# MLA rotary queries: the first eight heads transposed by the block-transpose and DRAM exchange instead of the tensor engine, with a new slot order in the rotary query tile

A Trainium2 kernel in Tile, reviewed for correctness before it was run.

## The reference

~~~python
import math
import jax, jax.numpy as jnp
from jax import lax
import numpy as np
D_MODEL = 2048
BATCH = 1
SEQ = 256
DEPTH = 2
N_MIXERS = 4
ROPE_THETA = 500000.0
ROT_FRACTION = 4
NORM_EPS = 1e-6
NEG_INF = -1e30
Q_BLOCK = 128
MOBA_HEADS = D_MODEL // 128
MOBA_HEAD_DIM = 128
MOBA_BLOCK = 256
MOBA_TOPK = 3
MOBA_Q_CHUNK = 32
MLA_HEADS = D_MODEL // 128
MLA_Q_RANK = D_MODEL // 4
MLA_KV_RANK = D_MODEL // 4
MLA_NOPE_DIM = 128
MLA_ROPE_DIM = 64
MLA_V_DIM = 128
SWA_HEADS = D_MODEL // 64
SWA_KV_HEADS = SWA_HEADS // 8
SWA_HEAD_DIM = 64
SWA_WINDOW = 128
DIFF_HEADS = D_MODEL // 256
DIFF_HEAD_DIM = 128
D_FF = ((8 * D_MODEL // 3 + 255) // 256) * 256
CONV_WIDTH = 3
kernel_name = 'hybrid_moba_mla_swa_diff_convffn'
F32 = jnp.float32
def _n_layers_of(m):
    return (DEPTH - m + N_MIXERS - 1) // N_MIXERS
def rms_norm(x, g):
    xf = x.astype(F32)
    y = xf * lax.rsqrt(jnp.mean(xf * xf, axis=-1, keepdims=True) + NORM_EPS)
    return (y * g.astype(F32)).astype(x.dtype)
def rope(x, pos, rot_dim):
    half = rot_dim // 2
    inv = ROPE_THETA ** (-jnp.arange(half, dtype=F32) / half)
    ang = pos.astype(F32)[:, None] * inv[None, :]
    cos = jnp.cos(ang)[None, :, None, :]
    sin = jnp.sin(ang)[None, :, None, :]
    xr = x[..., :rot_dim].astype(F32)
    x1, x2 = xr[..., :half], xr[..., half:]
    rot = jnp.concatenate([x1 * cos - x2 * sin, x2 * cos + x1 * sin], axis=-1).astype(x.dtype)
    return jnp.concatenate([rot, x[..., rot_dim:]], axis=-1)
def sweep_query_blocks(fn, arrays, block):
    B, S = arrays[0].shape[:2]
    nq = S // block
    blocks = tuple(jnp.moveaxis(a.reshape((B, nq, block) + a.shape[2:]), 1, 0) for a in arrays)
    out = lax.map(lambda xs: fn(xs[0], *xs[1]), (jnp.arange(nq), blocks))
    return jnp.moveaxis(out, 0, 1).reshape((B, S) + out.shape[3:])
def moba_attention(h, pos, wq, wk, wv, gq, gk, wo):
    B, S, _ = h.shape
    H, dh, BLK, QC = MOBA_HEADS, MOBA_HEAD_DIM, MOBA_BLOCK, MOBA_Q_CHUNK
    rot = dh // ROT_FRACTION
    q = rope(rms_norm((h @ wq).reshape(B, S, H, dh), gq), pos, rot)
    k = rope(rms_norm((h @ wk).reshape(B, S, H, dh), gk), pos, rot)
    v = (h @ wv).reshape(B, S, H, dh)
    pad = (-S) % BLK
    q, k, v = (jnp.pad(a, ((0, 0), (0, pad), (0, 0), (0, 0))) for a in (q, k, v))
    nb = (S + pad) // BLK
    topk = min(MOBA_TOPK, nb)
    kb = k.reshape(B, nb, BLK, H, dh).transpose(0, 3, 1, 2, 4)
    vb = v.reshape(B, nb, BLK, H, dh).transpose(0, 3, 1, 2, 4)
    k_mean = jnp.mean(kb.astype(F32), axis=3).astype(k.dtype)
    scale = dh ** -0.5
    b_idx = jnp.arange(B)[:, None, None, None]
    h_idx = jnp.arange(H)[None, :, None, None]
    blk_ids = jnp.arange(nb)
    key_off = jnp.arange(BLK)
    def chunk(c, qc):
        q_pos = c * QC + jnp.arange(QC)
        own = (c * QC) // BLK
        gate = jnp.einsum('bqhd,bhnd->bhqn', qc, k_mean).astype(F32)
        gate = jnp.where(blk_ids < own, gate, NEG_INF)
        _, idx = lax.top_k(gate, topk)
        valid = idx < own
        k_sel = kb[b_idx, h_idx, idx]
        v_sel = vb[b_idx, h_idx, idx]
        s_sel = jnp.einsum('bqhd,bhqnkd->bhqnk', qc, k_sel).astype(F32) * scale
        s_sel = jnp.where(valid[..., None], s_sel, NEG_INF).reshape(B, H, QC, topk * BLK)
        k_own = lax.dynamic_index_in_dim(kb, own, axis=2, keepdims=False)
        v_own = lax.dynamic_index_in_dim(vb, own, axis=2, keepdims=False)
        s_own = jnp.einsum('bqhd,bhkd->bhqk', qc, k_own).astype(F32) * scale
        s_own = jnp.where(own * BLK + key_off[None, :] <= q_pos[:, None], s_own, NEG_INF)
        p = jax.nn.softmax(jnp.concatenate([s_sel, s_own], axis=-1), axis=-1).astype(v.dtype)
        p_sel = p[..., :topk * BLK].reshape(B, H, QC, topk, BLK)
        p_own = p[..., topk * BLK:]
        return (jnp.einsum('bhqnk,bhqnkd->bqhd', p_sel, v_sel)
                + jnp.einsum('bhqk,bhkd->bqhd', p_own, v_own))
    o = sweep_query_blocks(chunk, (q,), QC)[:, :S]
    return o.reshape(B, S, H * dh) @ wo
def mla_attention(h, pos, wq_a, g_qa, wq_b, wkv_a, g_kva, wkv_b, g_qn, g_kn, g_qr, g_kr, wo):
    B, S, _ = h.shape
    H, NOPE, RD, VD = MLA_HEADS, MLA_NOPE_DIM, MLA_ROPE_DIM, MLA_V_DIM
    cq = rms_norm(h @ wq_a, g_qa)
    q = (cq @ wq_b).reshape(B, S, H, NOPE + RD)
    q_nope = rms_norm(q[..., :NOPE], g_qn)
    q_rope = rope(rms_norm(q[..., NOPE:], g_qr), pos, RD)
    kv_a = h @ wkv_a
    ckv = rms_norm(kv_a[..., :MLA_KV_RANK], g_kva)
    k_rope = rope(rms_norm(kv_a[..., MLA_KV_RANK:], g_kr)[:, :, None, :], pos, RD)[:, :, 0]
    kv = (ckv @ wkv_b).reshape(B, S, H, NOPE + VD)
    k_nope = rms_norm(kv[..., :NOPE], g_kn)
    v = kv[..., NOPE:]
    scale = (NOPE + RD) ** -0.5
    def block(i, qn, qr):
        q_pos = i * Q_BLOCK + jnp.arange(Q_BLOCK)
        s = (jnp.einsum('bqhd,bkhd->bhqk', qn, k_nope)
             + jnp.einsum('bqhr,bkr->bhqk', qr, k_rope)).astype(F32) * scale
        s = jnp.where(pos[None, :] <= q_pos[:, None], s, NEG_INF)
        p = jax.nn.softmax(s, axis=-1).astype(v.dtype)
        return jnp.einsum('bhqk,bkhd->bqhd', p, v)
    o = sweep_query_blocks(block, (q_nope, q_rope), Q_BLOCK)
    return o.reshape(B, S, H * VD) @ wo
def swa_attention(h, pos, wq, wk, wv, gq, gk, sinks, wo):
    B, S, _ = h.shape
    HQ, HKV, dh, W = SWA_HEADS, SWA_KV_HEADS, SWA_HEAD_DIM, SWA_WINDOW
    G = HQ // HKV
    rot = dh // ROT_FRACTION
    q = rope(rms_norm((h @ wq).reshape(B, S, HQ, dh), gq), pos, rot)
    k = rope(rms_norm((h @ wk).reshape(B, S, HKV, dh), gk), pos, rot)
    v = (h @ wv).reshape(B, S, HKV, dh)
    nb = S // W
    qb = q.reshape(B, nb, W, HKV, G, dh)
    def with_prev(a):
        ab = a.reshape(B, nb, W, HKV, dh)
        prev = jnp.pad(ab, ((0, 0), (1, 0), (0, 0), (0, 0), (0, 0)))[:, :nb]
        return jnp.concatenate([prev, ab], axis=2)
    kk, vv = with_prev(k), with_prev(v)
    s = jnp.einsum('bnqkgd,bnjkd->bnkgqj', qb, kk).astype(F32) * dh ** -0.5
    qi = jnp.arange(W)[:, None]
    kj = jnp.arange(2 * W)[None, :]
    dist = qi + W - kj
    band = (dist >= 0) & (dist < W)
    valid = band[None] & ((kj >= W)[None] | (jnp.arange(nb) > 0)[:, None, None])
    s = jnp.where(valid[None, :, None, None], s, NEG_INF)
    sink = jnp.broadcast_to(sinks.astype(F32).reshape(1, 1, HKV, G, 1, 1), s.shape[:-1] + (1,))
    p = jax.nn.softmax(jnp.concatenate([s, sink], axis=-1), axis=-1)[..., :2 * W].astype(v.dtype)
    o = jnp.einsum('bnkgqj,bnjkd->bnqkgd', p, vv).reshape(B, S, HQ * dh)
    return o @ wo
def diff_attention(h, pos, wq, wk, wv, gq, gk, lq1, lk1, lq2, lk2, g_sub, wo, lambda_init):
    B, S, _ = h.shape
    H, dh = DIFF_HEADS, DIFF_HEAD_DIM
    rot = dh // ROT_FRACTION
    def qk(w, g):
        a = rms_norm((h @ w).reshape(B, S, H * 2, dh), g)
        return rope(a, pos, rot).reshape(B, S, H, 2, dh)
    q = qk(wq, gq)
    k = qk(wk, gk)
    v = (h @ wv).reshape(B, S, H, 2 * dh)
    lam = (jnp.exp(jnp.sum(lq1.astype(F32) * lk1.astype(F32)))
           - jnp.exp(jnp.sum(lq2.astype(F32) * lk2.astype(F32))) + lambda_init)
    scale = dh ** -0.5
    def block(i, qb):
        q_pos = i * Q_BLOCK + jnp.arange(Q_BLOCK)
        s = jnp.einsum('bqhcd,bkhcd->bhcqk', qb, k).astype(F32) * scale
        s = jnp.where(pos[None, :] <= q_pos[:, None], s, NEG_INF)
        p = jax.nn.softmax(s, axis=-1)
        a = (p[:, :, 0] - lam * p[:, :, 1]).astype(v.dtype)
        return jnp.einsum('bhqk,bkhe->bqhe', a, v)
    o = sweep_query_blocks(block, (q,), Q_BLOCK)
    o = rms_norm(o, g_sub) * (1.0 - lambda_init)
    return o.reshape(B, S, H * 2 * dh) @ wo
def conv_glu_ffn(h, w_gate, w_up, conv_w, conv_b, w_down):
    g = h @ w_gate
    g = lax.conv_general_dilated(
        g, conv_w[:, None, :].astype(g.dtype), window_strides=(1,),
        padding=[(CONV_WIDTH - 1, 0)], dimension_numbers=('NWC', 'WIO', 'NWC'),
        feature_group_count=g.shape[-1]) + conv_b.astype(g.dtype)
    return (jax.nn.silu(g) * (h @ w_up)) @ w_down
def setup_inputs(seed: int = 0) -> dict:
    key = jax.random.key(seed)
    ks = iter(jax.random.split(key, 64))
    D = D_MODEL
    nA, nB, nC, nD = (_n_layers_of(m) for m in range(N_MIXERS))
    out_s = (2 * DEPTH) ** -0.5
    def w(shape, fan_in, scale=1.0):
        return jax.random.normal(next(ks), shape, F32) * (scale * fan_in ** -0.5)
    def gain(shape):
        return 1.0 + 0.02 * jax.random.normal(next(ks), shape, F32)
    def small(shape, s):
        return s * jax.random.normal(next(ks), shape, F32)
    inp = {}
    inp['x'] = jax.random.normal(next(ks), (BATCH, SEQ, D), F32)
    inp['attn_norm'] = gain((DEPTH, D))
    inp['ffn_norm'] = gain((DEPTH, D))
    ad = MOBA_HEADS * MOBA_HEAD_DIM
    inp['moba_wq'] = w((nA, D, ad), D)
    inp['moba_wk'] = w((nA, D, ad), D)
    inp['moba_wv'] = w((nA, D, ad), D)
    inp['moba_gq'] = gain((nA, MOBA_HEAD_DIM))
    inp['moba_gk'] = gain((nA, MOBA_HEAD_DIM))
    inp['moba_wo'] = w((nA, ad, D), ad, out_s)
    inp['mla_wq_a'] = w((nB, D, MLA_Q_RANK), D)
    inp['mla_g_qa'] = gain((nB, MLA_Q_RANK))
    inp['mla_wq_b'] = w((nB, MLA_Q_RANK, MLA_HEADS * (MLA_NOPE_DIM + MLA_ROPE_DIM)), MLA_Q_RANK)
    inp['mla_wkv_a'] = w((nB, D, MLA_KV_RANK + MLA_ROPE_DIM), D)
    inp['mla_g_kva'] = gain((nB, MLA_KV_RANK))
    inp['mla_wkv_b'] = w((nB, MLA_KV_RANK, MLA_HEADS * (MLA_NOPE_DIM + MLA_V_DIM)), MLA_KV_RANK)
    inp['mla_g_qn'] = gain((nB, MLA_NOPE_DIM))
    inp['mla_g_kn'] = gain((nB, MLA_NOPE_DIM))
    inp['mla_g_qr'] = gain((nB, MLA_ROPE_DIM))
    inp['mla_g_kr'] = gain((nB, MLA_ROPE_DIM))
    inp['mla_wo'] = w((nB, MLA_HEADS * MLA_V_DIM, D), MLA_HEADS * MLA_V_DIM, out_s)
    inp['swa_wq'] = w((nC, D, SWA_HEADS * SWA_HEAD_DIM), D)
    inp['swa_wk'] = w((nC, D, SWA_KV_HEADS * SWA_HEAD_DIM), D)
    inp['swa_wv'] = w((nC, D, SWA_KV_HEADS * SWA_HEAD_DIM), D)
    inp['swa_gq'] = gain((nC, SWA_HEAD_DIM))
    inp['swa_gk'] = gain((nC, SWA_HEAD_DIM))
    inp['swa_sinks'] = small((nC, SWA_HEADS), 0.5)
    inp['swa_wo'] = w((nC, SWA_HEADS * SWA_HEAD_DIM, D), SWA_HEADS * SWA_HEAD_DIM, out_s)
    dq = DIFF_HEADS * 2 * DIFF_HEAD_DIM
    inp['diff_wq'] = w((nD, D, dq), D)
    inp['diff_wk'] = w((nD, D, dq), D)
    inp['diff_wv'] = w((nD, D, dq), D)
    inp['diff_gq'] = gain((nD, DIFF_HEAD_DIM))
    inp['diff_gk'] = gain((nD, DIFF_HEAD_DIM))
    inp['diff_lq1'] = small((nD, DIFF_HEAD_DIM), 0.1)
    inp['diff_lk1'] = small((nD, DIFF_HEAD_DIM), 0.1)
    inp['diff_lq2'] = small((nD, DIFF_HEAD_DIM), 0.1)
    inp['diff_lk2'] = small((nD, DIFF_HEAD_DIM), 0.1)
    inp['diff_g_sub'] = gain((nD, 2 * DIFF_HEAD_DIM))
    inp['diff_wo'] = w((nD, dq, D), dq, out_s)
    inp['ffn_w_gate'] = w((DEPTH, D, D_FF), D)
    inp['ffn_w_up'] = w((DEPTH, D, D_FF), D)
    inp['ffn_conv_w'] = w((DEPTH, CONV_WIDTH, D_FF), CONV_WIDTH)
    inp['ffn_conv_b'] = small((DEPTH, D_FF), 0.02)
    inp['ffn_w_down'] = w((DEPTH, D_FF, D), D_FF, out_s)
    return inp
def reference(x, attn_norm, ffn_norm,
              moba_wq, moba_wk, moba_wv, moba_gq, moba_gk, moba_wo,
              mla_wq_a, mla_g_qa, mla_wq_b, mla_wkv_a, mla_g_kva, mla_wkv_b,
              mla_g_qn, mla_g_kn, mla_g_qr, mla_g_kr, mla_wo,
              swa_wq, swa_wk, swa_wv, swa_gq, swa_gk, swa_sinks, swa_wo,
              diff_wq, diff_wk, diff_wv, diff_gq, diff_gk,
              diff_lq1, diff_lk1, diff_lq2, diff_lk2, diff_g_sub, diff_wo,
              ffn_w_gate, ffn_w_up, ffn_conv_w, ffn_conv_b, ffn_w_down):
    pos = jnp.arange(x.shape[1], dtype=jnp.int32)
    for i in range(DEPTH):
        m, j = i % N_MIXERS, i // N_MIXERS
        h = rms_norm(x, attn_norm[i])
        if m == 0:
            y = moba_attention(h, pos, moba_wq[j], moba_wk[j], moba_wv[j],
                               moba_gq[j], moba_gk[j], moba_wo[j])
        elif m == 1:
            y = mla_attention(h, pos, mla_wq_a[j], mla_g_qa[j], mla_wq_b[j], mla_wkv_a[j],
                              mla_g_kva[j], mla_wkv_b[j], mla_g_qn[j], mla_g_kn[j],
                              mla_g_qr[j], mla_g_kr[j], mla_wo[j])
        elif m == 2:
            y = swa_attention(h, pos, swa_wq[j], swa_wk[j], swa_wv[j], swa_gq[j],
                              swa_gk[j], swa_sinks[j], swa_wo[j])
        else:
            lambda_init = 0.8 - 0.6 * math.exp(-0.3 * i)
            y = diff_attention(h, pos, diff_wq[j], diff_wk[j], diff_wv[j], diff_gq[j],
                               diff_gk[j], diff_lq1[j], diff_lk1[j], diff_lq2[j],
                               diff_lk2[j], diff_g_sub[j], diff_wo[j], lambda_init)
        x = x + y
        h = rms_norm(x, ffn_norm[i])
        x = x + conv_glu_ffn(h, ffn_w_gate[i], ffn_w_up[i], ffn_conv_w[i],
                             ffn_conv_b[i], ffn_w_down[i])
    return x
_drawn_inputs = setup_inputs
def setup_inputs(seed=0):
    import zlib
    import numpy as np
    out = dict(_drawn_inputs(seed))
    spreads = {}
    factors = {'attn_norm': 8.0,
     'ffn_norm': 4.728,
     'moba_gq': 8.0,
     'moba_gk': 8.0,
     'mla_g_qa': 8.0,
     'mla_g_kva': 8.0,
     'mla_g_qn': 8.0,
     'mla_g_kn': 8.0,
     'mla_g_qr': 8.0,
     'mla_g_kr': 8.0,
     'ffn_conv_b': 6.89}
    for name, (base, spread) in spreads.items():
        noise = np.random.default_rng([zlib.crc32(name.encode()), seed]).standard_normal(out[name].shape)
        drawn = base * np.exp(spread * noise) if base else spread * noise
        out[name] = __import__('jax').numpy.asarray(drawn.astype(out[name].dtype))
    for name, factor in factors.items():
        out[name] = (out[name] * factor).astype(out[name].dtype)
    return out
~~~

## The kernel before

This version passed the check below.

Parts that the change does not touch are left out, as marked.

~~~python
import math
from contextlib import ExitStack
import numpy as np
import concourse.bass as bass
import concourse.tile as tile
from concourse import mybir
from concourse._compat import with_exitstack
F32 = mybir.dt.float32
F32R = mybir.dt.float32r
BF16 = mybir.dt.bfloat16
AF = mybir.ActivationFunctionType
ALU = mybir.AluOpType
PSUM = bass.MemoryType.PSUM
P = 128
S = 256
D = 2048
NT = S // P
KD = D // P
H = 16
DFF = 5632
NF = DFF // P
EPS = 1e-6
FAR = 1e30
MOBA_SCALE = 128 ** -0.5
MLA_SCALE = 192 ** -0.5
KVN = 288
C_AN, C_FN, C_GQA, C_GKVA, C_GQN, C_GKN, C_CW = 0, 32, 64, 68, 72, 73, 74
C_CB = C_CW + 6 * NF
C_END = C_CB + 2 * NF
T_MC, T_MS, T_LC, T_LS = 0, 64, 128, 256
T_END = 384
G_Q, G_K, G_QR, G_KR = 0, 32, 64, 128
G_END = 192
AHEAD_UNITS = 6
AHEAD_PIECES = 4
SINGLE_UNITS = 8
WO_OPEN = 8
ROOM = 64
BY_TOKEN, BY_FEATURE = (8, 8), (24, 56)
H_START = 8
H_TILES = 0, 4, 16
# ... lines 42 to 48 left out
class Stream:
# ... lines 50 to 56 left out
    def load(self, upto):
        while self.loaded < min(upto, len(self.units)):
            u = self.loaded
            src, k, n = self.units[u]
            t = self.raw_pool.tile([P, 2 * 512], F32, name="raw")
# ... lines 62 to 66 left out
    def begin(self, load_x):
# ... lines 68 to 70 left out
        for u in range(AHEAD_UNITS):
            src, k, n = self.units[u]
            self.raw[u] = t = self.raw_pool.tile([P, 2 * 512], F32, name="raw")
# ... lines 74 to 81 left out
    def split(self, upto):
        while self.split_to < min(upto, len(self.pieces)):
# ... lines 84 to 88 left out
            hi = self.part_pool.tile([P, 512 + ROOM], F32R, name="whi")[:, b : b + max(n, 512)]
            lo = self.part_pool.tile([P, 512 + ROOM], F32R, name="wlo")[:, c : c + max(n, 512)]
# ... lines 91 to 102 left out
def trunk(ctx: ExitStack, tc: tile.TileContext, a, out):
    nc = tc.nc
    const = ctx.enter_context(tc.tile_pool(name="const", bufs=1))
    keep = ctx.enter_context(tc.tile_pool(name="keep", bufs=1))
    raw_pool = ctx.enter_context(tc.tile_pool(name="raw", bufs=AHEAD_UNITS))
    part_pool = ctx.enter_context(tc.tile_pool(name="parts", bufs=AHEAD_PIECES + 1))
    small = ctx.enter_context(tc.tile_pool(name="small", bufs=4))
    ps_acc = ctx.enter_context(tc.tile_pool(name="ps_acc", bufs=4, space=PSUM))
    ps_tp = ctx.enter_context(tc.tile_pool(name="ps_tp", bufs=2, space=PSUM))
    ps_sc = ctx.enter_context(tc.tile_pool(name="ps_sc", bufs=2, space=PSUM))
    dram = ctx.enter_context(tc.tile_pool(name="dram", bufs=2, space=bass.MemoryType.DRAM))
# ... lines 114 to 147 left out
    att_pool = att.enter_context(tc.tile_pool(name="att", bufs=2))
    xT = keep.tile([P, KD, S], F32, name="xT")
    par = const.tile([P, C_END], F32, name="par")
    nc.gpsimd.dma_start(par[:, :C_CW], a["par"][:, :C_CW])
    ones = const.tile([P, 1], F32, name="ones")
    nc.gpsimd.memset(ones, 1.0)
    zeros = const.tile([P, 512], BF16, name="zeros")
    nc.vector.memset(zeros, 0.0)
    idle = ps_sc.tile([P, 512], F32, name="sc")
    for _ in range(12):
        mm(idle, zeros[:, :P], zeros, start=True, stop=True)
    ws.begin(lambda j0, j1: nc.sync.dma_start(xT[:, j0:j1, :], a["xT"][:, j0:j1, :]))
    warm = const.tile([P, 1], F32, name="warm")
    nc.scalar.activation(warm, ones, AF.Square)
    tab = const.tile([P, T_END], F32, name="tab")
    gains = const.tile([P, G_END], F32, name="gains")
    gcol = const.tile([P, 2], F32, name="gcol")
    mtab = att_pool.tile([P, 2, 2 * NT, 32], F32, name="mtab", bufs=1)
# ... lines 166 to 184 left out
    ident = const.tile([P, P], F32, name="ident")
# ... lines 186 to 190 left out
    mhalf = const.tile([P, 64], F32, name="mhalf")
    nc.gpsimd.memset(mhalf, -0.5)
    mask = const.tile([P, 3 * P], F32, name="mask")
# ... lines 194 to 210 left out
    def tok_major(state, lhs, kt, k_last, t_hi, t_lo, n):
        if kt == 0:
            state["acc"] = [ps_acc.tile([P, 512], F32, name="acc") for _ in range(NT)]
# ... lines 214 to 226 left out
    def open_bank(state):
        state["acc"] = ps_acc.tile([P, 512], F32, name="acc")
    def feat_major(state, rhs, k0, k_last, first, t_hi, t_lo, n, half=0):
# ... lines 230 to 233 left out
        for k in range(n // P):
            kt = k0 + k
            w_hi, w_lo = t_hi[:, k * P : (k + 1) * P], t_lo[:, k * P : (k + 1) * P]
            mm(o, w_hi, src[:, kt, :S], start=first and k == 0, stop=False, skip_group_check=True)
            mm(o, w_hi, src[:, kt, S:], start=False, stop=False, skip_group_check=True)
            mm(o, w_lo, src[:, kt, :S], start=False, stop=kt == k_last, skip_group_check=True)
    class Norm:
        def __init__(self, gain_col, spread):
            self.gain_col, self.spread = gain_col, spread
            self.h, self.sq = None, {}
        def high(self, j):
            if self.h is None:
                tiles = []
                for i in range(2):
                    k = H_TILES[i + 1] - H_TILES[i]
                    t = keep.tile([P, k * 2 * S + 64], F32R, name=f"h{i}")
# ... lines 250 to 253 left out
        def low(self, j):
            g = par[:, self.gain_col + j : self.gain_col + j + 1]
            hi, lo = self.h[:, j, :S], self.h[:, j, S:]
            nc.vector.scalar_tensor_tensor(
                lo, xT[:, j, :], g, hi.bitcast(F32), op0=ALU.mult, op1=ALU.subtract
            )
        def scaled(self, j):
            self.high(j)
            self.low(j)
        def square(self, j):
            if j == 0:
                self.acc = small.tile([P, S], F32, name="nacc", bufs=1)
                nc.scalar.activation(self.acc, xT[:, j, :], AF.Square)
            else:
                self.sq[j] = small.tile([P, S], F32, name="nsq", bufs=3)
# ... lines 269 to 282 left out
        def sums(self):
            self.rstd = column_rstd(self.acc, 1.0 / D)
        def rows(self):
            self.rstd_b = spread_rows(self.rstd) if self.spread else None
    def column_rstd(acc, inv_n):
        st = ps_tp.tile([P, 512], F32, name="tp")
        for t in range(NT):
            mm(st[:, t : t + 1], acc[:, t * P : (t + 1) * P], ones, start=True, stop=True)
        ms = small.tile([P, NT], F32, name="ms")
        nc.vector.tensor_scalar(ms, st[:, :NT], inv_n, EPS, op0=ALU.mult, op1=ALU.add)
        r = small.tile([P, NT], F32, name="rstd")
        nc.gpsimd.tensor_tensor(r, ms, mhalf[:, :NT], op=ALU.pow)
        return r
    def spread_rows(r):
        pb = ps_tp.tile([P, 512], F32, name="tp")
# ... lines 298 to 301 left out
        rb = small.tile([P, S], F32, name="rstd_b", bufs=1)
        nc.scalar.copy(rb, pb[:, :S])
        return rb
    def residual(state, j, half):
# ... lines 306 to 310 left out
    def last_out(state, j, half):
        for t, queue in enumerate((nc.scalar, nc.sync)):
            s = slice(t * P, (t + 1) * P)
            o = half * S + t * P
            nc.vector.tensor_tensor(xT[:, j, s], xT[:, j, s], state["acc"][:, o : o + P], op=ALU.add)
            queue.dma_start(out[:, j, s], xT[:, j, s])
    def cross_out(srcs, b):
        w = b.shape[1] // P
        there = dram.tile([4, 32, 4, w * 32], F32, name=f"there{w}")
# ... lines 320 to 330 left out
    class Heads:
        def __init__(self, state, n_heads, dh, gain, rot, tabs, scale, later=False):
            self.state, self.n, self.dh, self.gain, self.later = state, n_heads, dh, gain, later
            self.rot, self.tabs, self.scale = rot, tabs, scale
            self.sq = {}
        def evac(self):
            n, dh = self.n, self.dh
            if dh == P:
                self.x = att_pool.tile([P, NT, n, dh], F32, name="qk", bufs=2)
            else:
                self.x = att_pool.tile([P, NT, n, dh], F32, name="qr", bufs=1)
            self.ss = small.tile([P, NT, n], F32, name="ss")
            for t in range(NT):
                dst = self.x[:, t].rearrange("p n d -> p (n d)")
                src = self.state["acc"][t][:, : n * dh]
                if self.scale is None or self.later:
                    nc.scalar.copy(dst, src)
                else:
                    nc.scalar.activation(dst, src, AF.Copy, scale=self.scale()[:, t : t + 1])
        def squared(self, t):
            if self.gain is not None:
                if t == 0:
                    self.blk = att_pool.tile([P, NT, 4 * P], F32, name="blk", bufs=1)
                sq = self.blk[:, t]
            else:
                sq = att_pool.tile([P, 16 * 32], F32, name="sq" if self.dh == P else "ro2", bufs=2)
# ... lines 357 to 362 left out
        def rstd(self):
            n = self.n
            ms = small.tile([P, NT * n], F32, name="hms")
# ... lines 366 to 376 left out
            self.r = small.tile([P, NT * n], F32, name="hr")
# ... lines 378 to 386 left out
        def rotate(self, t, stages=range(4)):
# ... lines 388 to 390 left out
            hf = rot // 2
            tb, C, Sn = self.tabs
            ct = tb[:, C + t * rot : C + (t + 1) * rot]
            st = tb[:, Sn + t * rot : Sn + (t + 1) * rot]
            x = self.x[:, t]
            def over(s):
                return s[:, None, :].to_broadcast([P, n, s.shape[1]])
            def part(name):
                r = att_pool.tile([P, n * rot], F32, name=name, bufs=2)
                return r.rearrange("p (n r) -> p n r", n=n)
            if 0 in stages:
                self.rot_parts = part("ro1"), part("ro2")
            t1, t2 = self.rot_parts
            if 0 in stages:
                nc.vector.tensor_tensor(t1, x[:, :, :rot], over(ct), op=ALU.mult)
            if 1 in stages:
                nc.vector.tensor_tensor(t2[:, :, :hf], x[:, :, hf:rot], over(st[:, :hf]), op=ALU.mult)
            if 2 in stages:
                nc.vector.tensor_tensor(t2[:, :, hf:], x[:, :, :hf], over(st[:, hf:]), op=ALU.mult)
            if 3 in stages:
                nc.vector.tensor_tensor(x[:, :, :rot], t1, t2, op=ALU.add)
        def cross(self):
            b = att_pool.tile([P, NT * 4 * P], F32, name="blk", bufs=1)
            self.there = cross_out([self.x[:, t].rearrange("p n d -> p (n d)") for t in range(NT)], b)
        def crossed(self):
            cross_in(self.x.rearrange("p t n d -> p (t n d)"), self.there)
        def heads_of(self):
            x = self.x.rearrange("p t n d -> p (t n d)")
            return x.rearrange("p (i m c) -> p m i c", i=4, c=32)
        def turned(self, dst, pair, i0):
            tp = ps_tp.tile([P, 512], F32, name="tp")
            flat = self.x.rearrange("p t n d -> p t (n d)")
            for i in range(2):
                for t in range(NT):
                    c = (i0 + i) * P
                    nc.tensor.transpose(
                        tp[:, (i * NT + t) * P : (i * NT + t + 1) * P], flat[:, t, c : c + P], ident
                    )
            pair["tp"] = tp
    def three(o, w_hi, w_lo, m_hi, m_lo, start, stop, **flags):
        mm(o, w_hi, m_hi, start=start, stop=False, **flags)
        mm(o, w_hi, m_lo, start=False, stop=False, **flags)
        mm(o, w_lo, m_hi, start=False, stop=stop, **flags)
    class Head:
        def __init__(self, h, qT, kT, v, i, oT, rope=None, pair=None):
            self.h, self.qT, self.kT, self.v, self.i = h, qT, kT, v, i
            self.oT, self.rope, self.pair = oT, rope, pair
            self.apart = rope is not None and h >= H // 2
        def scores(self):
            sc = ps_sc.tile([P, 512], F32, name="sc")
# ... lines 441 to 443 left out
            first_, second = sc[:, :P], sc[:, P : 3 * P]
            last = self.rope is None
            flags = {} if last else {"skip_group_check": True}
            mm(first_, q0[:, i], k0[i // 2][:, i % 2], start=True, stop=last, **flags)
            k_hi, k_lo = (k[i // 2][:, part, i % 2] for part in range(2))
            three(second, q1[:, 0, i], q1[:, 1, i], k_hi, k_lo, last, last, **flags)
            if last:
                return
            qr, kr = self.rope()
            if self.apart:
                ends = sc.rearrange("p (b s) -> p b s", b=4)[:, 0:4:3]
                mm(ends, qr[:, :P], kr[:, :, :P], start=False, stop=True, **flags)
            else:
                for part in range(2):
                    mm(first_, qr[:, :P], kr[:, part, :P], start=False, stop=part == 1, **flags)
            for part in range(2):
                mm(second, qr[:, P:], kr[:, part], start=False, stop=part == 1, **flags)
        def biased(self):
            if self.pair:
                self.s_first, self.s_second = self.pair.scores_of(self.i % 2)
            else:
                self.s = att_pool.tile([P, 3 * P], F32, name="s", bufs=3)
                self.s_first, self.s_second = self.s[:, :P], self.s[:, P:]
            self.st = small.tile([P, 6], F32, name="sst")
# ... lines 468 to 491 left out
        def turn(self):
            tp = ps_tp.tile([P, 512], F32, name="tp")
# ... lines 494 to 496 left out
        def turned(self):
            pT = att_pool.tile([P, 2, S], F32R, name="pT", bufs=2)
            self.pT1 = att_pool.tile([P, P], F32, name="pT1", bufs=2)
            self.pT = hi, lo = pT[:, 0], pT[:, 1]
            nc.scalar.copy(hi, self.tp[:, :S])
            nc.scalar.copy(self.pT1, self.tp[:, S : 3 * P])
            nc.vector.tensor_tensor(lo, self.tp[:, :S], hi.bitcast(F32), op=ALU.subtract)
        def values(self):
            o = ps_sc.tile([P, 512], F32, name="sc")
            if self.pair:
                self.pT, self.pT1 = self.pair.turned_of(self.i % 2)
            v = self.v()
            vs = slice(self.i * P, (self.i + 1) * P)
            v0, v1 = v
            three(o[:, :S], v0[:, 0, vs], v0[:, 1, vs], self.pT[0], self.pT[1], True, False)
            mm(o[:, P:S], v1[:, vs], self.pT1, start=False, stop=True)
            self.o = o
        def parted(self):
            oT = self.oT()
            hi, lo = oT[:, self.h, :S], oT[:, self.h, S:]
            nc.scalar.copy(hi, self.o[:, :S])
            nc.vector.tensor_tensor(lo, self.o[:, :S], hi.bitcast(F32), op=ALU.subtract)
        def plan(self, q, q_values, q_turn=None):
            q_turn = q_turn or q + 6
            at(q, self.scores)
            at(q, self.biased)
            late = self.rope is not None
            at(q + 1 + (late and q_turn == q + 6), self.exps)
            at(q + 2 + late + (late and q_turn == q + 6), self.normal)
# ... lines 526 to 529 left out
    class Pair:
        def __init__(self):
            self.s = self.pT = None
        def scores_of(self, t):
            if self.s is None:
                self.s = att_pool.tile([P, 6 * P], F32, name="s", bufs=2)
            blocks = self.s.rearrange("p (b s) -> p b s", b=6)
            return blocks[:, 2 * t], blocks[:, 2 * t + 1 : 5 + t : 3 - t]
        def cross(self):
            b = att_pool.tile([P, 6 * P], F32, name="sblk", bufs=1)
            self.there = cross_out([self.s], b)
        def crossed(self):
            cross_in(self.s, self.there)
        def turned(self):
            src = self.s.rearrange("p (i n c) -> p n i c", i=4, n=6)
            self.pT = att_pool.tile([P, 2, 2, S], F32R, name="pT", bufs=1)
            self.pT1 = att_pool.tile([P, 2, P], F32, name="pT1", bufs=1)
            hi, lo = (
                self.pT[:, part].rearrange("p t (n i c) -> p (t n) i c", n=2, i=4) for part in range(2)
            )
            nc.scalar.copy(hi, src[:, :4])
            nc.vector.tensor_tensor(lo, src[:, :4], hi.bitcast(F32), op=ALU.subtract)
            nc.scalar.copy(self.pT1.rearrange("p t (i c) -> p t i c", i=4), src[:, 4:])
        def turned_of(self, t):
            return (self.pT[:, 0, t], self.pT[:, 1, t]), self.pT1[:, t]
        def plan(self, heads, q, q_values):
            for hd in heads:
                at(q, hd.scores)
                at(q, hd.biased)
            for hd in heads:
                at(q + 1, hd.exps)
            for hd in heads:
                at(q + 2, hd.normal)
            at(q + 3, self.cross)
            at(q + 5, self.crossed)
            first_in(q_values - 2, 1, self.turned)
            for hd in heads:
                first_in(q_values, 0, hd.values)
                first_in(q_values, 0, hd.parted)
    n1 = Norm(C_AN, False)
    env = {}
    def moba_tiles(g):
        if g == 0:
            env["oT"] = att_pool.tile([P, H, 2 * S], F32R, name="oT", bufs=1)
        env["qT", g] = (
            att_pool.tile([P, 4, P], F32, name="q0"), att_pool.tile([P, 2, 4, P], F32R, name="q1"),
        )
        env["kT", g] = (
            att_pool.tile([P, 2, 2, P], F32, name="k0").rearrange("p b i s -> b p i s"),
            att_pool.tile([P, 2, 2, 2, S], F32R, name="k", bufs=1).rearrange("p b k i s -> b p k i s"),
        )
        env["v", g] = (
            att_pool.tile([P, 2, 512], F32R, name="v"), att_pool.tile([P, 512], F32, name="v1"),
        )
    def copied(dst, src, gain):
        if gain is None:
            nc.scalar.copy(dst, src)
        else:
            nc.scalar.activation(dst, src, AF.Copy, scale=gain)
    def rest_of(lo, src, hi, gain):
        if gain is None:
            nc.vector.tensor_tensor(lo, src, hi.bitcast(F32), op=ALU.subtract)
        else:
            nc.vector.scalar_tensor_tensor(
                lo, src, gain, hi.bitcast(F32), op0=ALU.mult, op1=ALU.subtract
            )
    def queries_out(dst, tp, i0, gain=None):
        q0, q1 = dst
        src = tp.rearrange("p (a t s) -> p a t s", a=2, t=NT)
        hi, lo = q1[:, 0, i0 : i0 + 2], q1[:, 1, i0 : i0 + 2]
        copied(hi, src[:, :, 1], gain)
        copied(q0[:, i0 : i0 + 2], src[:, :, 0], gain)
        rest_of(lo, src[:, :, 1], hi, gain)
    def keys_out(dst, tp, i0, gain=None):
        k0, k = dst
        src = tp.rearrange("p (a s) -> p a s", a=2)
        hi, lo = (k[i0 // 2][:, part] for part in range(2))
        copied(hi, src, gain)
        copied(k0[i0 // 2], src[:, :, :P], gain)
        rest_of(lo, src, hi, gain)
    def crossed_queries(dst, hs):
# ... lines 611 to 613 left out
        nc.scalar.activation(src[:, 1], src[:, 1], AF.Copy, scale=gcol[:, :1])
        nc.scalar.copy(hi, src[:, 1])
        nc.vector.tensor_tensor(lo, src[:, 1], hi.bitcast(F32), op=ALU.subtract)
        copied(q0.rearrange("p n (i c) -> p n i c", c=32), src[:, 0], gcol[:, :1])
    def crossed_keys(dst, hs):
        k0, k = dst
        for b in range(2):
            src = hs.heads_of()[:, 4 * b : 4 * b + 4]
            hi, lo = (k[b][:, part].rearrange("p n (t i c) -> p (n t) i c", t=NT, c=32) for part in range(2))
            nc.scalar.copy(hi, src)
            nc.vector.tensor_tensor(lo, src, hi.bitcast(F32), op=ALU.subtract)
            nc.scalar.copy(k0[b].rearrange("p n (i c) -> p n i c", c=32), src[:, 0::2])
    def evac_parts(state, key, scale):
        v0, v1 = env[key]
        hi, lo = v0[:, 0], v0[:, 1]
        first_, second = (state["acc"][t][:, :512] for t in range(NT))
        if scale is None:
            nc.scalar.copy(hi, first_)
            nc.vector.tensor_tensor(lo, first_, hi.bitcast(F32), op=ALU.subtract)
            nc.scalar.copy(v1, second)
            return
        r = scale()
        nc.scalar.activation(hi, first_, AF.Copy, scale=r[:, 0:1])
        nc.vector.scalar_tensor_tensor(
            lo, first_, r[:, 0:1], hi.bitcast(F32), op0=ALU.mult, op1=ALU.subtract
        )
        nc.scalar.activation(v1, second, AF.Copy, scale=r[:, 1:2])
    def plan_heads(q, hs, key, out, apart, total, rest):
        at(q, hs.evac)
        for t in range(NT):
            at(q + 1 + apart * t, hs.squared, t)
            at(q + total + apart * t, hs.sums, t)
        q += rest
        at(q, hs.rstd)
        for t in range(NT):
            at(q + 2 + 2 * t, hs.scaled, t)
            at(q + 3 + 2 * t, hs.rotate, t)
        at(q + 6, hs.cross)
        at(q + 8, hs.crossed)
        at(q + 17, lambda: out(env[key], hs))
    at(-1, n1.scaled, 0)
    def signed_gains():
# ... lines 656 to 676 left out
    for g in range(4):
        for kind in "qkv":
            state = {"first": g == 0 and kind == "q"}
            for kt in range(KD):
                q = add(tok_major, state, lambda: n1.h, kt, KD - 1)
                if g == 0 and kind == "q" and kt + 1 < KD:
                    first(q + 1, n1.scaled, kt + 1)
# ... lines 684 to 694 left out
            else:
                i = "qk".index(kind)
                tabs = mtab[:, i].rearrange("p a r -> p (a r)"), 0, NT * 32
                hs = Heads(state, 4, P, kind, 32, tabs, lambda: n1.rstd, later=g == 0)
                plan_heads(q, hs, (("qT", "kT")[i], g), (crossed_queries, crossed_keys)[i],
                           *((0, 2, 3) if g else ((2, 5, 15), (0, 4, 6))[i]))
                q_k = q
        for b in range(2):
            pair = Pair()
            heads = [
                Head(
                    4 * g + i, lambda g=g: env["qT", g], lambda g=g: env["kT", g], lambda g=g: env["v", g],
                    i, lambda: env["oT"], pair=pair,
                )
                for i in (2 * b, 2 * b + 1)
            ]
            q0 = q_k + ((22, 28) if 0 < g < 3 else (22, 25) if g else (25, 29))[b]
            pair.plan(heads, q0, q0 + 14)
    def plan_wo(norm, order):
        states = {}
# ... lines 715 to 718 left out
        for j, kq in order:
# ... lines 720 to 723 left out
            def work(t_hi, t_lo, n, j=j, kq=kq, pr=pr, fresh=fresh):
                if fresh:
                    open_bank(states[pr])
                feat_major(states[pr], lambda: env["oT"], 4 * kq, KD - 1, fresh, t_hi, t_lo, n, j % 2)
            last = add(work)
            done[j] = done.get(j, 0) + 1
# ... lines 730 to 741 left out
        at(last + 3, norm.sums)
        at(last + 4, norm.rows)
        return last
    n2 = Norm(C_FN, True)
    plan_wo(n2, WO_ORDER)
    ffn = {}
    def open_ffn(layer):
# ... lines 749 to 753 left out
        ffn["pool"] = ffn["stack"].enter_context(tc.tile_pool(name=f"ffn{layer}", bufs=2))
        ffn["a"] = ffn["pool"].tile([P, NF, 2 * S], F32R, name="a", bufs=1)
        ffn["g"] = [ffn["pool"].tile([P, S + 2], F32, name=f"g{i}", bufs=1) for i in range(2)]
        for g in ffn["g"]:
            nc.vector.memset(g[:, 0:2], 0.0)
    class FTile:
# ... lines 760 to 770 left out
        def conv_last(self):
            self.c = ffn["pool"].tile([P, S], F32, name="c")
# ... lines 773 to 787 left out
        def high(self):
            nc.scalar.copy(ffn["a"][:, self.j, :S], self.c)
        def low(self):
            a_ = ffn["a"]
            nc.vector.tensor_tensor(
                a_[:, self.j, S:], self.c, a_[:, self.j, :S].bitcast(F32), op=ALU.subtract
            )
    def plan_gate_up(layer, norm):
        for j in range(NF):
            f = FTile(layer, j, norm)
            for kind, st in (("g", f.gate), ("u", f.up)):
                for kq in range(4):
                    q = add(lambda t_hi, t_lo, n, st=st, kq=kq: feat_major(
                        st, lambda: norm.h, 4 * kq, KD - 1, kq == 0, t_hi, t_lo, n))
                if kind == "g":
                    if j == 0:
# ... lines 804 to 813 left out
    plan_gate_up(0, n2)
    n3 = Norm(C_AN + KD, False)
    def plan_down_feat(norm):
        for j in range(KD):
            st = {}
            for kq in range(NF // 4):
                q = add(lambda t_hi, t_lo, n, st=st, kq=kq: feat_major(
                    st, lambda: ffn["a"], 4 * kq, NF - 1, kq == 0, t_hi, t_lo, n))
            if norm is None and j == KD - 1:
                at(q, last_out, st, j, 0)
# ... lines 824 to 836 left out
    def open_mla():
        nonlocal att_pool
        ffn["stack"].close()
        att_pool = att2.enter_context(tc.tile_pool(name="att2", bufs=2))
        env["ckv"] = att_pool.tile([P, NT, 2 * KVN], F32, name="ckv", bufs=1)
        env["ckvT"] = att_pool.tile([P, 4, 2 * S], F32R, name="ckvT", bufs=1)
        env["cqT"] = att_pool.tile([P, 4, 2 * S], F32R, name="cqT", bufs=1)
        env["oT"] = att_pool.tile([P, H, 2 * S], F32R, name="oT", bufs=1)
        env["qrT"] = att_pool.tile([P, 8, S], F32R, name="qrT", bufs=1)
# ... lines 846 to 851 left out
    def kva_squares(half):
        if half == 0:
            env["kvss"] = small.tile([P, NT, 3], F32, name="kvss")
        cols = ((0, 0, KVN),) if half == 0 else ((1, KVN, 512), (2, 512, 576))
        for t in range(NT):
            for k, lo, hi in cols:
                junk = att_pool.tile([P, 512], F32, name="kvjunk", tag="ro1", bufs=2)
# ... lines 859 to 863 left out
    def kva_rstd():
        ss = env["kvss"]
        ms = small.tile([P, NT, 2], F32, name="kvms")
# ... lines 867 to 870 left out
        env["kvr"] = small.tile([P, NT * 2], F32, name="kvr")
# ... lines 872 to 880 left out
    def kr_rotate(t):
        if t == 0:
            env["krr"] = att_pool.tile([P, NT, 2, 64], F32, name="krr", bufs=1)
# ... lines 884 to 890 left out
        t1 = att_pool.tile([P, 64], F32, name="kro1", bufs=2)
        t2 = att_pool.tile([P, 64], F32, name="kro2", bufs=2)
# ... lines 893 to 897 left out
    def kva_turn(r):
        tp = ps_tp.tile([P, 512], F32, name="tp")
# ... lines 900 to 906 left out
        nc.vector.scalar_tensor_tensor(
            lo, tp[:, :S], g, hi.bitcast(F32), op0=ALU.mult, op1=ALU.subtract
        )
    def kr_turn():
        tp = ps_tp.tile([P, 512], F32, name="tp")
# ... lines 912 to 915 left out
        env["kr"] = att_pool.tile([P, 2, S], F32R, name="kr", tag="ckv", bufs=1)
        hi, lo = env["kr"][:, 0], env["kr"][:, 1]
        nc.scalar.copy(hi, tp[:, :S])
        nc.vector.tensor_tensor(lo, tp[:, :S], hi.bitcast(F32), op=ALU.subtract)
    cq = {}
    def cq_part(state, r):
# ... lines 922 to 924 left out
        nc.scalar.activation(hi, src, AF.Copy, scale=g)
        nc.vector.scalar_tensor_tensor(lo, src, g, hi.bitcast(F32), op0=ALU.mult, op1=ALU.subtract)
        if r == 0:
            cq["acc"] = att_pool.tile([P, S], F32, name="cacc", bufs=1)
            nc.scalar.activation(cq["acc"], src, AF.Square)
        else:
            sq = small.tile([P, S], F32, name="nsq", bufs=3)
            nc.scalar.activation(sq, src, AF.Square)
            nc.vector.tensor_tensor(cq["acc"], cq["acc"], sq, op=ALU.add)
    def cq_sums():
        st = ps_tp.tile([P, 512], F32, name="tp")
        for t in range(NT):
            mm(st[:, t : t + 1], cq["acc"][:, t * P : (t + 1) * P], ones, start=True, stop=True)
        ms = small.tile([P, NT], F32, name="cms")
        r = n3.rstd
# ... lines 940 to 943 left out
        f = small.tile([P, NT], F32, name="cf")
        nc.gpsimd.tensor_tensor(f, ms, mhalf[:, :NT], op=ALU.pow)
        cq["scale"] = small.tile([P, NT], F32, name="cscale", bufs=1)
        nc.vector.tensor_tensor(cq["scale"], f, r, op=ALU.mult)
    for r in range(4):
        state = {}
        for kq in range(4):
            q = add(lambda t_hi, t_lo, n, st=state, kq=kq: feat_major(
                st, lambda: n3.h, 4 * kq, KD - 1, kq == 0, t_hi, t_lo, n))
            if r == 0 and kq == 0:
                at(q, open_mla)
        at(q, cq_part, state, r)
    at(q + 2, cq_sums)
    def gained_tables():
        gt = env["gtab"] = att_pool.tile([P, 2 * NT, 64], F32, name="gtab", bufs=1)
        g = gains[:, G_QR : G_QR + 64]
        def over(s):
            return s[:, None, :].to_broadcast([P, NT, s.shape[1]])
        tc_ = tab[:, T_LC : T_LC + NT * 64].rearrange("p (t r) -> p t r", t=NT)
        ts_ = tab[:, T_LS : T_LS + NT * 64].rearrange("p (t r) -> p t r", t=NT)
        nc.vector.tensor_tensor(gt[:, :NT], tc_, over(g), op=ALU.mult)
        nc.vector.tensor_tensor(gt[:, NT:, :32], ts_[:, :, :32], over(g[:, 32:]), op=ALU.mult)
        nc.vector.tensor_tensor(gt[:, NT:, 32:], ts_[:, :, 32:], over(g[:, :32]), op=ALU.mult)
    at(q_start + 10, gained_tables)
    at(q_start + 26, lambda: nc.scalar.activation(warm, ones, AF.Exp))
    class Rotary:
        def __init__(self, pair, i0):
            self.pair, self.i0 = pair, i0
        def out(self, i):
            heads = env["qrT"][:, 4 * (self.i0 // 2) + 2 * i : 4 * (self.i0 // 2) + 2 * i + 2]
            tp = self.pair["tp"].rearrange("p (a s) -> p a s", a=2)
            rows, rest = (slice(k * 64, (k + 1) * 64) for k in (i, 1 - i))
            nc.scalar.copy(heads[rows], tp[rows])
            nc.vector.tensor_tensor(heads[rest], tp[rows], heads[rows].bitcast(F32), op=ALU.subtract)
    def rotary_queries(u, steps):
        state = {}
        for kt in range(4):
            q = add(tok_major, state, lambda: env["cqT"], kt, 3)
        hs = Heads(state, 8, 64, None, 64, None, lambda: cq["scale"])
        steps = iter(q + n for n in steps)
        def rotate(t, stage):
            hs.tabs = (env["gtab"].rearrange("p a r -> p (a r)"), 0, NT * 64)
            hs.rotate(t, (stage,))
        at(q, hs.evac)
        for t in range(NT):
            at(q + (2 + t) * u, hs.squared, t)
        for t in range(NT):
            at(next(steps), hs.sums, t)
        at(next(steps), hs.rstd)
        for t in range(NT):
            at(next(steps), hs.scaled, t)
        for t in range(NT):
            for stage in range(4):
                at(next(steps), rotate, t, stage)
        for i0 in (0, 2):
            pair = {}
            n = next(steps)
            at(n, lambda p=pair, i0=i0: hs.turned(None, p, i0))
            parts = Rotary(pair, i0)
            at(n, parts.out, 0)
            at(n + 1, parts.out, 1)
    rotary_queries(0, (1, 2, 2, 4, 5, 6, 7, 7, 8, 9, 11, 11, 12, 13, 15))
    def two_tiles(state, kt, t_hi, t_lo, n):
        for i in range(2):
            c = slice(i * KVN, (i + 1) * KVN)
            tok_major(state, lambda: n3.h, kt + i, KD - 1, t_hi[:, c], t_lo[:, c], KVN)
    for half in range(2):
        state = {}
        for kt in range(0, KD, 2):
            q = add(two_tiles, state, kt)
        at(q, kva_evac, state, half)
        at(q + (0 if half else 2), kva_squares, half)
    def open_room():
        for name, i, dt in (("room", 0, F32), ("rparts", 1, F32R)):
            k = H_TILES[i + 1] - H_TILES[i]
            t = keep.tile([P, k * 2 * S + 64], dt, name=name, tag=f"h{i}")
            env[name] = t[:, H_START : H_START + k * 2 * S].rearrange("p (k s) -> p k s", k=k)
    at(q, open_room)
    at(q, kva_rstd)
    at(q + 3, kva_scale)
    for r in range(4):
        at(q + 5 + r, kva_turn, r)
    for t in range(NT):
        at(q + 9 + t, kr_rotate, t)
    at(q + 13, kr_turn)
    def mla_tiles(g):
# ... lines 1030 to 1037 left out
        if g == 1:
            env["k0b"] = att_pool.tile([P, 2, P], F32, name="k0b", tag="krr", bufs=1)
# ... lines 1040 to 1044 left out
    def with_gain(out, c):
        return lambda dst, tp, i0: out(dst, tp, i0, par[:, c : c + 1])
    def plan_latent(q, hs, key, out, squares, sums, rest, scaled, turns):
        at(q, hs.evac)
        for t in range(NT):
            at(q + squares[t], hs.squared, t)
            at(q + sums[t], hs.sums, t)
            at(q + scaled[t], hs.scaled, t)
        at(q + rest, hs.rstd)
        for i0, turn in zip((0, 2), turns):
            pair = {}
            at(q + turn, lambda p=pair, i0=i0: hs.turned(None, p, i0))
            at(q + turn, lambda p=pair, i0=i0: out(env[key], p["tp"], i0))
    for g in range(4):
        for kind in "kqv" if g else "qrkv":
            if kind == "r":
                rotary_queries(1, (6, 10, 12, 14, 15, 16, 18, 18, 21, 24, 27, 27, 28, 31, 43))
                continue
            state = {}
            for kt in range(4):
                q = add(tok_major, state, lambda kind=kind: env["cqT" if kind == "q" else "ckvT"], kt, 3)
            if kind == ("k" if g else "q"):
                at(q, mla_tiles, g)
            if kind == "v":
                at(q, evac_parts, state, ("v", g), None)
            else:
                q_q = q
                hs = Heads(state, 4, P, None, 0, None, (lambda: cq["scale"]) if kind == "q" else None)
                c, put = (C_GQN, queries_out) if kind == "q" else (C_GKN, keys_out)
                steps = {
                    "q": ((0, 1), (1, 3), 3, (5, 7), (9, 10)), "k": ((0, 0), (1, 2), 2, (5, 7), (10, 11)),
                }[kind]
                if g == 0:
                    steps = {
                        "q": ((1, 1), (3, 4), 5, (8, 9), (11, 12)), "k": ((1, 1), (3, 4), 4, (6, 7), (9, 10)),
                    }[kind]
                plan_latent(q, hs, ("qT" if kind == "q" else "kT", g), with_gain(put, c), *steps)
        for i in range(4):
            hd = Head(
                4 * g + i, lambda g=g: env["qT", g], lambda g=g: env["kT", g], lambda g=g: env["v", g],
                i, lambda: env["oT"],
                rope=lambda h=4 * (g % 2) + 2 * (i % 2) + i // 2: (env["qrT"][:, h], env["kr"]),
            )
            q0 = q_q + 11 + 3 * i
            last = g == i == 3
            hd.plan(q0, q0 + (7 if last else 8 if i == 3 else 9), q0 + 5 if last else None)
    n4 = Norm(C_FN + KD, True)
    plan_wo(n4, WO_ORDER2)
    plan_gate_up(1, n4)
    plan_down_feat(None)
    assert len(quanta) == len(ws.pieces), (len(quanta), len(ws.pieces))
    ws.split(1)
    for f, args in side.pop(-1):
        f(*args)
    for q, (f, args) in enumerate(quanta):
        for g, gargs in ahead.pop(q, []):
            g(*gargs)
        ws.split(q + min(1 + q // 6, AHEAD_PIECES))
        f(*args, *ws.take(q))
        for g, gargs in (*leading.get(q, ([], []))[0], *leading.pop(q, ([], []))[1], *side.pop(q, [])):
            g(*gargs)
    assert not leading
    for q in sorted(side):
# ... lines 1108 to 1120 left out
WO_ORDER = WO_ORDER2 = wo_order(WO_OPEN)
# ... lines 1122 to 1178 left out
def kernel(**inputs):
    import concourse.bacc as bacc
    from concourse.bass_utils import run_bass_kernel_spmd
    nc = bacc.Bacc("TRN2", target_bir_lowering=False, num_devices=1)
    arrays, aps = {}, {}
    for name, v in _layout(inputs).items():
        v = np.ascontiguousarray(v)
        arrays[f"in_{name}"] = v
        aps[name] = nc.dram_tensor(
            f"in_{name}", v.shape, mybir.dt.from_np(v.dtype), kind="ExternalInput"
        ).ap()
    out = nc.dram_tensor("out_0", (P, KD, S), F32, kind="ExternalOutput").ap()
# ... lines 1191 to 1195 left out
~~~

## The change

The first batch of rotary queries is to reach feature-major layout through `Heads.cross` and `Heads.crossed`, the route the MoBA heads already use, instead of through tensor-engine transposes and PSUM. `rotary_crossed` then splits the result into its high part and the remainder inside `env["qrT"]`, one token tile and one head parity at a time. The slots of `qrT` are renumbered so that each such step writes four adjacent slots, and `Rotary.out` and the heads' `rope` lambda follow the new order. The exchange buffer borrows the `"qk"` tag so that no further SBUF is taken.

~~~diff
--- before.py
+++ after.py
@@ -408,10 +408,10 @@
             if 2 in stages:
                 nc.vector.tensor_tensor(t2[:, :, hf:], x[:, :, :hf], over(st[:, hf:]), op=ALU.mult)
             if 3 in stages:
                 nc.vector.tensor_tensor(x[:, :, :rot], t1, t2, op=ALU.add)
-        def cross(self):
-            b = att_pool.tile([P, NT * 4 * P], F32, name="blk", bufs=1)
+        def cross(self, tag="blk", bufs=1):
+            b = att_pool.tile([P, NT * 4 * P], F32, name="blk", tag=tag, bufs=bufs)
             self.there = cross_out([self.x[:, t].rearrange("p n d -> p (n d)") for t in range(NT)], b)
         def crossed(self):
             cross_in(self.x.rearrange("p t n d -> p (t n d)"), self.there)
         def heads_of(self):
@@ -969,14 +969,20 @@
     class Rotary:
         def __init__(self, pair, i0):
             self.pair, self.i0 = pair, i0
         def out(self, i):
-            heads = env["qrT"][:, 4 * (self.i0 // 2) + 2 * i : 4 * (self.i0 // 2) + 2 * i + 2]
+            heads = env["qrT"][:, 4 * i + self.i0 : 4 * i + self.i0 + 2]
             tp = self.pair["tp"].rearrange("p (a s) -> p a s", a=2)
             rows, rest = (slice(k * 64, (k + 1) * 64) for k in (i, 1 - i))
             nc.scalar.copy(heads[rows], tp[rows])
             nc.vector.tensor_tensor(heads[rest], tp[rows], heads[rows].bitcast(F32), op=ALU.subtract)
-    def rotary_queries(u, steps):
+    def rotary_crossed(hs, i, t):
+        src = hs.x.rearrange("p t n d -> p (t n d)").rearrange("p (i n t c) -> p t n i c", i=4, n=4, t=NT)
+        heads = env["qrT"][:, 4 * i : 4 * i + 4, t * P : (t + 1) * P].rearrange("p n (i c) -> p n i c", c=32)
+        rows, rest = (slice(k * 64, (k + 1) * 64) for k in (i, 1 - i))
+        nc.scalar.copy(heads[rows], src[rows, t])
+        nc.vector.tensor_tensor(heads[rest], src[rows, t], heads[rows].bitcast(F32), op=ALU.subtract)
+    def rotary_queries(u, steps, crossing=False):
         state = {}
         for kt in range(4):
             q = add(tok_major, state, lambda: env["cqT"], kt, 3)
         hs = Heads(state, 8, 64, None, 64, None, lambda: cq["scale"])
@@ -994,16 +1000,23 @@
             at(next(steps), hs.scaled, t)
         for t in range(NT):
             for stage in range(4):
                 at(next(steps), rotate, t, stage)
+        if crossing:
+            at(next(steps), hs.cross, "qk", 2)
+            at(next(steps), hs.crossed)
+            for i in range(2):
+                for t in range(NT):
+                    at(next(steps), rotary_crossed, hs, i, t)
+            return
         for i0 in (0, 2):
             pair = {}
             n = next(steps)
             at(n, lambda p=pair, i0=i0: hs.turned(None, p, i0))
             parts = Rotary(pair, i0)
             at(n, parts.out, 0)
             at(n + 1, parts.out, 1)
-    rotary_queries(0, (1, 2, 2, 4, 5, 6, 7, 7, 8, 9, 11, 11, 12, 13, 15))
+    rotary_queries(0, (1, 2, 2, 4, 5, 6, 7, 7, 8, 9, 11, 11, 12, 13, 15, 23, 24, 25, 26), True)
     def two_tiles(state, kt, t_hi, t_lo, n):
         for i in range(2):
             c = slice(i * KVN, (i + 1) * KVN)
             tok_major(state, lambda: n3.h, kt + i, KD - 1, t_hi[:, c], t_lo[:, c], KVN)
@@ -1082,9 +1095,9 @@
         for i in range(4):
             hd = Head(
                 4 * g + i, lambda g=g: env["qT", g], lambda g=g: env["kT", g], lambda g=g: env["v", g],
                 i, lambda: env["oT"],
-                rope=lambda h=4 * (g % 2) + 2 * (i % 2) + i // 2: (env["qrT"][:, h], env["kr"]),
+                rope=lambda h=4 * (i % 2) + 2 * (g % 2) + i // 2: (env["qrT"][:, h], env["kr"]),
             )
             q0 = q_q + 11 + 3 * i
             last = g == i == 3
             hd.plan(q0, q0 + (7 if last else 8 if i == 3 else 9), q0 + 5 if last else None)
~~~

## The check

The check is the build for the chip, then a run in the instruction-level simulator with its race detector on. The run must end, and the outputs must be finite and agree with the reference within bounds. The ways it can end:

A. it passes
B. a data race: two accesses to the same memory (SBUF, PSUM or DRAM) that nothing orders, a PSUM bank conflict among them
C. a semaphore race: a wait that different increments can meet, or an increment or clear that is not ordered with a wait and can change what the wait sees
D. deadlock or hang: instructions wait on each other for ever, whether the build finds the cycle, the simulator stops, or the run times out
E. NaN or inf turns up in an output or on the way
F. wrong values: finite, but they differ from the reference by more than the check allows
G. a read of memory that was never written or still holds another tile's data, or an access out of bounds
H. the build refuses the kernel: no space, an operand or instruction that the hardware rules do not allow, or a check of the builder such as low-precision accumulation
I. the chip stops the program with an error

## The review, before the run

Let R be the last quantum of `rotary_queries(0, …)`. The two latent halves end at R+16. Group 0 then runs "q" to R+20, "r" to R+24, "k" to R+28 and "v" to R+32.

**Least trusted: the `"qr"` tile.** It has `bufs=1`.
- The first batch's `rotary_crossed` calls run at R+23 to R+26.
- The second batch's `hs.evac` runs at R+24 and writes a new `"qr"` tile. The old tile therefore still has two traced readers, at R+25 and R+26, after its successor's first write.
- A release waits for all accessors of a tile, so the evacuation waits for those two ACT copies and two DVE subtracts.
- A cycle would need those readers to depend on the evacuation. They need only the incoming DMA of R+15 and unwritten parts of `qrT`, and they allocate nothing. The scheduler can place them first, so the cost is a delay and not a deadlock.
- Holding the two `"acc"` banks a little longer does not feed back into those readers.

**`"qk"` slots (`bufs=2`).** The exchange buffer is taken at R+13 and is done after its outgoing DMA. The q heads take a slot at R+20 and the k heads at R+28. Sizes agree: `NT * 4 * P` = 1024 floats, the same as `[P, NT, 4, 128]`. No new tag appears in `att2`. The MoBA calls keep `"blk"`, 1.

**Step count.** Two sums, one rstd, two scaled, eight rotate stages, cross, crossed and four splits make 19. The tuple has 19 entries. Rotation ends at R+12, before the cross at R+13.

**Layout after the exchange.** Each `x[:, t]` is 512 columns, that is four 128-wide blocks, each holding two 64-wide heads.
- `heads_of` reads the result as `(i m c)`. In `crossed_keys`, the slice `4 * b : 4 * b + 4` together with `src[:, 0::2]` for the first token tile implies m = 2n + t.
- The new `"p (i n t c) -> p t n i c"` uses exactly that order. The body of `cross_out` is not shown, so this rests on the MoBA consumer.
- Partition rows `64*i` to `64*i+63` hold the head of parity i. Tokens are `i*32 + c` on both sides.

**Slot map.** Local head 2n+i goes to slot 4i+n.
- For head i of group g, n = 2(g%2) + i//2 and the parity is i%2. That gives `4*(i%2) + 2*(g%2) + i//2`, the new lambda.
- `Rotary.out` writes 4i+i0 and 4i+i0+1, the same map.
- All eight slots, both token tiles and both row halves are written.

**Overwriting by the second batch.**
- `i0=0` writes slots 0, 1, 4, 5 at R+55 and R+56. Their group 0 readers run at R+39 to R+48.
- `i0=2` writes slots 2, 3, 6, 7 at R+67 and R+68. Their group 1 readers run at R+51 to R+60.
- Group 2 starts at R+63 and group 3 at R+75, each after its own write.
- First-batch writes end at R+26, before the first score at R+39.

**Operand rules.** The subtract now has two SBUF inputs, `src[rows, t]` and `heads[rows]`, both starting at partition 64i. The VectorE page of the Trainium skill ties the refusal and the hang to inputs that start in different places, so neither applies. The output in the other half was already used before. Patterns have three free dimensions (4, 4, 32), as in `crossed_keys`. The F32R outputs are written by ACT and DVE as before.

**In-place exchange.** `crossed` overwrites `x` after the block transposes read it. Tile orders that, and the DRAM tile `there8` is tracked as in MoBA, whose last use is long past.

**Numerics.** Both routes only move fp32 data. The high and remainder split is unchanged, and the rope product sums both halves against `kr` in either row order.

**Closures.** `hs` is local to each call, `at` already takes extra arguments, and `att_pool` is the MLA pool by R+13.

Chances: A 0.87, B 0.01, C 0.01, D 0.05, E 0.005, F 0.03, G 0.01, H 0.01, I 0.005.
Forecast: A.

## The result

The version deadlocked.

~~~text
DeadlockException: Deadlock detected!
Tile qr_14900 (needed by I-14902, InstActivation from kernel.py::349) is waiting for a slot of tag 'qr' (without tag= or offset=, a tile's tag is its name) of pool 'att2' (bufs=1); all of that tag's slots are held by qr_14420.
Tile raw_14931 (needed by I-14932, InstDMACopy from kernel.py::64) is waiting for a slot of tag 'raw' (without tag= or offset=, a tile's tag is its name) of pool 'raw' (bufs=6); all of that tag's slots are held by raw_14702, raw_14737, raw_14784, raw_14808, raw_14845, raw_14880.
If the tiles on a line above must be live at the same time, raise bufs= for their tag or give some of them another tag.
  line 1204, in kernel: with tile.TileContext(nc) as tc:
~~~

## The repair

A later version passed the same check. Against the failing version:

~~~diff
--- before.py
+++ after.py
@@ -1009,19 +1009,19 @@
                     at(next(steps), rotary_crossed, hs, i, t)
             return
         for i0 in (0, 2):
             pair = {}
             n = next(steps)
             at(n, lambda p=pair, i0=i0: hs.turned(None, p, i0))
             parts = Rotary(pair, i0)
             at(n, parts.out, 0)
             at(n + 1, parts.out, 1)
-    rotary_queries(0, (1, 2, 2, 4, 5, 6, 7, 7, 8, 9, 11, 11, 12, 13, 15, 23, 24, 25, 26), True)
+    rotary_queries(0, (1, 2, 2, 4, 5, 6, 7, 7, 8, 9, 11, 11, 12, 13, 15, 20, 21, 22, 23), True)
     def two_tiles(state, kt, t_hi, t_lo, n):
         for i in range(2):
             c = slice(i * KVN, (i + 1) * KVN)
             tok_major(state, lambda: n3.h, kt + i, KD - 1, t_hi[:, c], t_lo[:, c], KVN)
     for half in range(2):
         state = {}
         for kt in range(0, KD, 2):
             q = add(two_tiles, state, kt)
         at(q, kva_evac, state, half)
~~~

## Why

**Positions in code order.** Let R be the last quantum of `rotary_queries(0, …)`, the base its steps are added to.
- The two latent halves add 2 × 8 quanta and end at R+16.
- Group 0 goes through `"qrkv"`. Its "q" ends at R+20 and its "r", which is `rotary_queries(1, …)`, ends at R+24.
- `at(q, hs.evac)` of the second batch therefore runs at R+24.
- The failing tuple ends `15, 23, 24, 25, 26`. Here 15 is `hs.crossed`, and the four splits follow in the order (i, t) = (0,0), (0,1), (1,0), (1,1). Splits (1,0) and (1,1) run at R+25 and R+26.

**The fault.** `evac` gives 64-wide heads `self.x = att_pool.tile([P, NT, n, dh], F32, name="qr", bufs=1)`, one slot. Only `rotary_queries` makes such heads, and it is called twice. So `qr_14420` is the first batch's tile and `qr_14900` is the second's.

The waiter, I-14902, is the `nc.scalar.activation` in `evac` that first writes the second tile. It comes at R+24. The holder is the first tile, and two of the calls that read it come after the waiter: `rotary_crossed` reads `hs.x` at R+25 and R+26.

A tile's release depends on all its accessors, so the slot cannot be freed before those reads. The evacuation therefore waits for instructions that follow it in the code. Each of those splits begins with `nc.scalar.copy(heads[rows], src[rows, t])`, on the same engine as the waiting activation. The vector subtract then reads what that copy wrote. If ScalarE work keeps code order here, the copy cannot pass the activation, and the cycle is closed.

In the earlier version the last readers of `"qr"` were the transposes in `turned`, at R+13 and R+15. The change moved the last reader to R+26, past the next first write.

**The second line of the message.** The waiting load, `raw_14931`, is numbered after the blocked activation, and all six `raw` slots are held. The repair touches neither `raw` nor its `bufs`, and the check then passes. This line is a consequence of the first.

**The repair.** Only the last four numbers change, to `20, 21, 22, 23`. All four splits now precede R+24, so every access to the first tile comes before its successor's first write. This cures the cycle; it does not hide it. The split lines, the pattern in `rotary_crossed`, the slot order of `qrT`, the new `rope` index and the borrowed `"qk"` tag stay as they were. None of them caused this failure.

A second slot for `"qr"` would also separate the tiles. It would cost another `NT * 8 * 64` floats, 4 KiB per partition, and whether that fits is not shown (not run).

**Not settled.** The message names the waiter and the holder, but not the instruction that could not pass. That it was the ScalarE copy behind the activation is inferred from the code. Nor does the message say which consumers of the `raw` tiles were stuck, and part of the split code is left out.

## On a chip

The build stopped, so no program reached a chip. A program issued in this order, with the wait in front of the readers on ScalarE, would hang: the Trainium skill's PSUM page calls the ScalarE queue strict FIFO, and its page on debugging hangs lists unsatisfiable waits as a cause. No run above shows it on a chip.

## The review in hindsight

The review named the cause and chose another letter. It picked out the `"qr"` tile with `bufs=1`, placed the new evacuation at R+24 and the two late readers at R+25 and R+26, and said that the evacuation waits for them. It gave D 0.05.

The step that went wrong is "A cycle would need those readers to depend on the evacuation", closed with "The scheduler can place them first, so the cost is a delay and not a deadlock."

It checked data dependences and allocations only, and assumed without checking that later instructions may pass a blocked one. The code gives a reason for doubt. `evac` writes with `nc.scalar.activation`, and each late split starts with `nc.scalar.copy`, so waiter and reader share ScalarE with the waiter in front. The earlier version also had no reader of the first `"qr"` tile after R+15, so its passing gave no support for such reordering.

The rest of the review stands: the layout, the slot map, the step count and the operand rules are unchanged in the version that passed.

## What to carry to other kernels

When a change delays the last reader of a tile in a one-slot tag, work out its position in code order and compare it with the first write of the next tile of that tag. If a reader comes after that write and the engines' work keeps code order, count it as a likely deadlock, above all when both run on one engine; do not rely there on the scheduler to lift the reader over the blocked write. When a deadlock message names several tags, look for the one whose every slot is held by a tile with accesses still behind the waiter in the code: here the full `raw` pool cleared without being touched.
